# A change to a kernel

A Trainium2 kernel in raw Bass. Each change is traced through the code before it is run; then its result is given, and at the end why.

## The inputs

From the reference program:

~~~python
D_MODEL = 1024
BATCH = 1
SEQ = 512
DEPTH = 1
CHUNK = 64
N_PREV_CHUNKS = 8
HEAD_DIM = 64
N_HEADS_A = 8
REL_CLIP = 128
N_HEADS_B = 8
N_KV_B = 2
N_IDX_HEADS = 8
IDX_DIM = 64
TOPK_MAX = 256
Q_BLOCK = 128
ROPE_THETA = 500000.0
ROT_DIM = HEAD_DIM // 4
D_FF = 2816
EPS = 1e-6
WIDTH_A = N_HEADS_A * HEAD_DIM
WIDTH_B = N_HEADS_B * HEAD_DIM
WIDTH_KV_B = N_KV_B * HEAD_DIM
SPLIT_SIZES = (WIDTH_A, WIDTH_A, WIDTH_A,
               WIDTH_B, WIDTH_KV_B, WIDTH_KV_B,
               N_IDX_HEADS * IDX_DIM, IDX_DIM,
               N_IDX_HEADS,
               D_MODEL, D_MODEL)
D_IN = sum(SPLIT_SIZES)
N_MIXERS = 2
SB_HEADS = 16
SB_HEAD_DIM = D_MODEL // SB_HEADS
LRU_WIDTH = D_MODEL
LRU_BLOCKS = 16
LRU_BLOCK_W = LRU_WIDTH // LRU_BLOCKS
LRU_C = 8.0
CONV_W = 4
NORM_EPS = 1e-6
_drawn_inputs = setup_inputs
def setup_inputs(seed=0):
    out = dict(first_inputs(seed))
    for name, value in second_inputs(seed + 1).items():
        if name != "x":
            out[name + "_2"] = value
    return out
def setup_inputs(seed=0):
    import zlib
    import numpy as np
    out = dict(_drawn_inputs(seed))
    spreads = {}
    factors = {'n1_g': 4.362,
     'n2_g': 4.548,
     'rel_bias': 4.402,
     'n3_g': 6.512,
     'l0_ff1_norm_2': 6.249,
     'l0_mix_norm_2': 4.459,
     'l0_sb_q_norm_2': 8.0,
     'l0_sb_k_norm_2': 8.0,
     'l0_ff2_norm_2': 8.0}
    for name, (base, spread) in spreads.items():
        noise = np.random.default_rng([zlib.crc32(name.encode()), seed]).standard_normal(out[name].shape)
        drawn = base * np.exp(spread * noise) if base else spread * noise
        out[name] = __import__('jax').numpy.asarray(drawn.astype(out[name].dtype))
    for name, factor in factors.items():
        out[name] = (out[name] * factor).astype(out[name].dtype)
    return out
~~~

## The kernel

This version passes the check below. Parts that the changes do not touch are left out, as marked.

~~~python
from contextlib import ExitStack
import numpy as np
import concourse.bass as bass
from concourse import mybir
F32, F32R, BF16 = mybir.dt.float32, mybir.dt.float32r, mybir.dt.bfloat16
ACT, ALU = mybir.ActivationFunctionType, mybir.AluOpType
P = 128
TOK = 512
D = 1024
DT = D // P
FT = 2816 // P
QT = TOK // P
HD = 64
HEADS = 8
SB_HEADS = 16
CHUNK = 64
TOPK = min(256, TOK // 4)
EPS = 1e-6
NSLOT = 4
AHEAD = 2
UK = 8
DOWN = [(0, 8), (8, 16), (16, FT)]
UP_UNITS, DOWN_UNITS = 2 * FT, len(DOWN) * DT
PROJ_UNITS, GATE_UNITS, QKV_UNITS, OUT_UNITS = 23, 3 * DT, 3 * DT, DT
FFN_UNITS = UP_UNITS + DOWN_UNITS
U_FFN1 = 0
U_PROJ = U_FFN1 + FFN_UNITS
U_GATE = U_PROJ + PROJ_UNITS
U_OUT = U_GATE + GATE_UNITS
U_FFN2 = U_OUT + OUT_UNITS
U_FFN3 = U_FFN2 + FFN_UNITS
U_QKV = U_FFN3 + FFN_UNITS
U_SBO = U_QKV + QKV_UNITS
U_FFN4 = U_SBO + OUT_UNITS
UNITS = U_FFN4 + FFN_UNITS
FFN_BASE = [U_FFN1, U_FFN2, U_FFN3, U_FFN4]
FFN_RES, MIX_RES = [0, 2, 3, 5], [1, 4]
S_START, S_FFN1, S_MIX1, S_FINAL, S_FFN3, S_MIX2 = range(6)
T_START, T_FFN1, T_MIX1, T_FINAL, T_FFN3, T_MIX2 = range(6)
G_FINAL = 6
FFN_STAT = [S_START, S_MIX1, S_FINAL, S_MIX2]
FFN_INPUT = [T_START, T_MIX1, T_FINAL, T_MIX2]
KI, QI, KB, VB, QB, QA, KA, VA = range(8)
PROJ = [(KI, 0)] + [(what, t) for what in (QI, QA, KA, VA) for t in range(4)] + [
    (KB, 0), (VB, 0), (QB, 0), (QB, 1), (QB, 2), (QB, 3)]
PROJ_ALONE = 17
ROPE = [n for n, (what, _) in enumerate(PROJ) if what in (KI, QI, KB, QB)]
VALUES = [n for n, (what, _) in enumerate(PROJ) if what in (VA, VB)]
QUERY = (QI, QB, QA)
INDEX = [(i, h) for i in range(1, QT) for h in range(HEADS)]
INDEX_FROM, INDEX_EACH = 6, 3
ROUNDS = TOPK // 8
TOP_FROM, TOP_EACH = 9, 4
STEPS = [(br, i, h) for br in range(2) for i in range(QT) for h in range(HEADS)]
HALF = len(STEPS) // 2
GROUPS = 2 * QT
VALUE_BUFFER = (0, 2, 0, 2, 0)
LAST_STEP = len(STEPS) + 3
BETWEEN = len(PROJ) - PROJ_ALONE + 2 * DT
PROJ_STEPS = HALF - 2
def filled(m):
    if m < 0:
        return 0
    first = (len(PROJ) - PROJ_ALONE) * UK
    if m < PROJ_STEPS:
        return first * (m + 1) // PROJ_STEPS
    return first + 2 * DT * UK * (m + 1 - PROJ_STEPS) // (LAST_STEP + 1 - PROJ_STEPS)
STARTS = [next(m for m in range(LAST_STEP + 1) if filled(m) > UK * n) for n in range(BETWEEN)]
ENDS = [next(m for m in range(LAST_STEP + 1) if filled(m) >= UK * (n + 1)) for n in range(BETWEEN)]
FILL = [(10, 2), (10, 2)]
FAR = -1e30
OUTSIDE = -3.0e38
TAKEN = -3.2e38
TAKEN_BELOW = -3.1e38
def program(nc, weights, consts, consts_b, ropes, rel, gain_cols, head_gains, x, out):
    with ExitStack() as ctx:
        build(nc, ctx, weights, consts, consts_b, ropes, rel, gain_cols, head_gains, x, out)
def build(nc, ctx, weights, consts, consts_b, ropes, rel, gain_cols, head_gains, x, out):
    size = {F32: 4, F32R: 4, BF16: 2}
    fixed = [(nc.sbuf_base + 63) // 64 * 64]
    def place(name, shape, dt=F32, where=fixed):
        tensor = nc.alloc_sbuf_tensor_at(name, shape, dt, offset=where[0])
        where[0] += (int(np.prod(shape[1:])) * size[dt] + 31) // 32 * 32
        assert where[0] <= nc.sbuf_usable_end
        return tensor
    X = place("x_sb", [P, DT, TOK])
    xn_hi = place("xn_hi", [P, DT, TOK], F32R)
    xn_lo = place("xn_lo", [P, DT, TOK], F32R)
    raw = [place(f"raw{s}", [P, UK, P]) for s in range(NSLOT)]
    w_hi = [place(f"w_hi{s}", [P, UK, P], F32R) for s in range(NSLOT)]
    w_lo = [place(f"w_lo{s}", [P, UK, P], F32R) for s in range(NSLOT)]
    rstd = place("rstd", [P, TOK])
    ssq = place("ssq", [P, TOK])
    const = place("const", [P, 3, P])
    ident, mean_all, swap = (const[:, n, :] for n in range(3))
    const_r = place("const_r", [P, 3, P], F32R)
    mean_head_r, minus_upto_r, minus_ones_r = (const_r[:, n, :] for n in range(3))
    const_b = place("const_b", [P, 2, P], BF16)
    ident_b, far_b = const_b[:, 0, :], const_b[:, 1, :]
    gains = place("gains", [P, 7, DT])
# ... lines 101 to 139 left out
    def gate(j):
        return gates[:, (j + 12) % 16, :]
    width = [TOK - P * j for j in range(QT)]
    col = [0, width[0], width[0] + width[1] + width[3], width[0] + width[1]]
    SBW = sum(width)
# ... lines 145 to 157 left out
    PS = ctx.enter_context(nc.psum_tensor("ps", [P, 8, TOK], F32))
    ps_flat = PS[:, :, :].rearrange("p b n -> p (b n)")
    names = """hi_done lo_done unit_done consts_in to_round_in gains_in head_gains_in rope_in bias_in cols_ready
# ... lines 161 to 163 left out
        plain_made rope_scaled swap_done rope_sined rope_added
        wi_made ki_twice wt_turned wt_copied v_made v_turned v_copied
        idx_done relu_done idx_added score_ready top_found top_taken mask_ready bias_ready
        s_done s_biased p_made p_turned pt_copied pv_done inv_made o_normed o_turned o_hi_done
# ... lines 168 to 171 left out
    S = {name: ctx.enter_context(nc.semaphore(name)) for name in names}
    raw_landed = [ctx.enter_context(nc.semaphore(f"raw_landed{s}")) for s in range(NSLOT)]
    x_landed = [ctx.enter_context(nc.semaphore(f"x_landed{k}")) for k in range(DT)]
    def evacuated_1(n):
        what, t = PROJ[n]
        if n in ROPE:
            return S["rope_scaled"], ROPE.index(n) + 1
        if n in VALUES:
            return S["v_made"], VALUES.index(n) + 1
        return S["plain_made"], 1 + t + 4 * (what == KA)
    def evacuated_between(n):
        if n < len(PROJ) - PROJ_ALONE:
            return evacuated_1(PROJ_ALONE + n)
        return S["gate_in"], n + PROJ_ALONE - len(PROJ) + 1
    def unit_between(n):
        return U_PROJ + PROJ_ALONE + n
    def evacuated_2(n):
        t, c = divmod(n, 3)
        return (S["sv_made"], t + 1) if c == 2 else (S["qk_made"], 2 * t + c + 1)
# ... lines 191 to 193 left out
        def load(u, s):
            sp.dma_start(raw[s][:, :, :], weights[u]).then_inc(raw_landed[s], 16)
        def load_next(turn, s):
            sp.wait_ge(S["lo_done"], NSLOT * turn + (s + 1 - NSLOT))
            load(NSLOT * turn + s, s)
# ... lines 199 to 221 left out
        def rest(turn, s):
            pool.wait_ge(S["hi_done"], NSLOT * turn + (s + 1))
            nc.gpsimd.tensor_tensor(w_lo[s][:, :, :], raw[s][:, :, :], w_hi[s][:, :, :].bitcast(F32),
                                    ALU.subtract).then_inc(S["lo_done"], 1)
# ... lines 226 to 231 left out
    def _(pe):
        def unit(u, s, outs, tiles, before=None, start=True, stop=True, part=None):
            k0, k1 = part or (0, len(tiles))
            if k0 == 0:
                pe.wait_ge(S["lo_done"], u + 1)
            for k in range(k0, k1):
                hi, lo = tiles[k]
                if before:
                    before(k)
                opens = start and (k == 0 or outs[k] != outs[k - 1])
                ends = stop and (k == len(tiles) - 1 or outs[k] != outs[k + 1])
                to = PS[:, outs[k], :]
                pe.matmul(to, w_hi[s][:, k, :], hi, start=opens, stop=False)
                pe.matmul(to, w_hi[s][:, k, :], lo, start=False, stop=False)
                last = pe.matmul(to, w_lo[s][:, k, :], hi, start=False, stop=ends)
            if k1 == len(tiles):
                last.then_inc(S["unit_done"], 1)
        xn = [(xn_hi[:, k, :], xn_lo[:, k, :]) for k in range(DT)]
        def mean_square(stat):
            pe.wait_ge(S["ssq_done"], DT * (stat + 1))
            pe.matmul(PS[:, mean_bank(stat), :], mean_all, ssq[:, :], start=True, stop=True)\
              .then_inc(S["ms_done"], 1)
        def first_unit_waits(t, stat):
            def before(k):
                if k == DT - 1 and stat != S_START:
                    mean_square(stat)
                    if stat == S_FINAL:
                        pe.wait_ge(S["ssq2_done"], DT)
                        pe.matmul(PS[:, 5, :], mean_all, scratch[:, 0, :], start=True, stop=True)\
                          .then_inc(S["ms2_done"], 1)
                pe.wait_ge(S["xn_lo_done"], DT * t + k + 1)
            return before
        def ffn_up(n):
            def tile(F, j, before=None):
                u = FFN_BASE[n] + 2 * F
                for g in range(2):
                    unit(u + g, (FFN_BASE[n] + 2 * j + g) % NSLOT, [2 * j + g] * UK, xn, before if g == 0 else None)
            if n:
                pe.wait_ge(S["x_updated"], DT * FFN_RES[n])
            def first_mean(k):
                if k == 1:
                    pe.wait_ge(S["consts_in"], 32)
                    mean_square(S_START)
# ... lines 275 to 281 left out
            def body(it):
                for j in range(4):
                    pe.wait_ge(freed, 4 * it + (freed0 + j - 3))
                    for c, (k0, k1) in enumerate(kinds):
                        n_u = 4 * len(kinds)
                        at_unit = j * len(kinds) + c
                        unit(n_u * it + (u0 + at_unit), (u0 + at_unit) % NSLOT, [j] * (k1 - k0), tiles[k0:k1],
                             (lambda k, k0=k0: ready(k0 + k)) if j == 0 else None,
                             start=(c == 0), stop=(c == len(kinds) - 1))
            with pe.Fori(0, 2) as it:
                body(it)
        def ffn_down(n):
            def ready(k):
                if k == 0:
                    pe.wait_ge(S["h_lo_done"], FT * n + FT - 1)
                if k == FT - 1:
                    pe.wait_ge(S["h_lo_done"], FT * n + FT)
            pe.wait_ge(S["h_made"], FT * n + FT - 1)
            freed, freed0 = (S["x_updated"], DT * FFN_RES[n]) if n else (S["ssq_done"], DT * S_FFN1)
            residual(FFN_BASE[n] + UP_UNITS, DOWN,
                     [(h_hi[:, k, :], h_lo[:, k, :]) for k in range(FT)], ready, freed, freed0)
        def projection_1():
            pe.wait_ge(S["x_updated"], DT * (FFN_RES[0] + 1))
            for n in range(PROJ_ALONE):
                if n >= 4:
                    pe.wait_ge(*evacuated_1(n - 4))
                unit(U_PROJ + n, (U_PROJ + n) % NSLOT, [n % 4] * UK, xn,
                     first_unit_waits(T_FFN1, S_FFN1) if n == 0 else None)
                turn_1(n - 1)
                if n == 2:
                    pe.wait_ge(S["wi_made"], 1)
                    for i in range(QT):
                        last = pe.transpose(PS[:, 4, 8 * i:8 * i + 8],
                                            scratch[HD:HD + HEADS, 2, P * i:P * (i + 1)],
                                            ident[HD:HD + HEADS, HD:HD + HEADS])
                    last.then_inc(S["wt_turned"], 1)
                for m in index_steps(n):
                    i, h = INDEX[m]
                    if m == 0:
                        pe.wait_ge(S["rope_added"], 5)
                        pe.wait_ge(S["ki_twice"], 16)
                    if m == 1:
                        pe.wait_ge(S["rope_sined"], 5)
                    if m >= 2:
                        pe.wait_ge(S["relu_done"], m - 1)
                    r = HD * (h % 2)
                    pe.matmul(PS[:, 5 + m % 2, 0:P * (i + 1)], qi[r:r + HD, h // 2, P * i:P * (i + 1)],
                              ki[r:r + HD, 0:P * (i + 1)], start=True, stop=True).then_inc(S["idx_done"], 1)
            turn_1(PROJ_ALONE - 1)
        def turn_1(n):
            if n < 0:
                return
            if n in ROPE:
                k = ROPE.index(n)
                pe.wait_ge(S["rope_scaled"], k + 1)
                if k == 5:
                    pe.wait_ge(S["v_copied"], 4)
                elif k:
                    pe.wait_ge(S["rope_sined"], k)
                if k == 6:
                    pe.wait_ge(S["v_copied"], 5)
                pe.matmul(PS[:, 7, :], swap, scratch[:, 5, :], start=True, stop=True)\
                  .then_inc(S["swap_done"], 1)
            if n in VALUES:
                v = VALUES.index(n)
                pe.wait_ge(S["v_made"], v + 1)
                if v == 4:
                    pe.wait_ge(S["rope_sined"], 6)
                elif v:
                    pe.wait_ge(S["v_copied"], v)
                for i in range(QT):
                    last = pe.transpose(PS[:, 7, P * i:P * (i + 1)],
                                        scratch[:, VALUE_BUFFER[v], P * i:P * (i + 1)], ident)
                last.then_inc(S["v_turned"], 1)
        def between(m):
            for g in range(filled(m - 1), filled(m)):
                n, k = divmod(g, UK)
                u = unit_between(n)
                if k == 0 and n >= 2:
                    pe.wait_ge(*evacuated_between(n - 2))
                unit(u, u % NSLOT, [2 + n % 2] * UK, xn, part=(k, k + 1))
        def attention_1():
            pe.wait_ge(S["plain_made"], 8)
            pe.wait_ge(S["v_copied"], 4)
            pe.wait_ge(S["relu_done"], len(INDEX))
            for m in range(LAST_STEP + 1):
                if m < len(STEPS):
                    br, i, h = STEPS[m]
                    t, r = (h // 2, HD * (h % 2)) if br == 0 else (h % 4, HD * (h // 4))
                    q = (qa, qb)[br][r:r + HD, t, P * i:P * (i + 1)]
                    k = ka[r:r + HD, t, 0:P * (i + 1)] if br == 0 else kb[r:r + HD, 0:P * (i + 1)]
                    if br == 1 and i == 0 and h < 4:
                        pe.wait_ge(S["rope_added"], 7 + h)
                    if m >= 2:
                        pe.wait_ge(S["s_biased"], m - 1)
                    pe.matmul(PS[:, 4 + m % 2, 0:P * (i + 1)], q, k, start=True, stop=True)\
                      .then_inc(S["s_done"], 1)
                between(m)
                if 1 <= m <= len(STEPS):
                    n = m - 1
                    br, i, h = STEPS[n]
                    pe.wait_ge(S["p_made"], n + 1)
                    if n >= 1:
                        pe.wait_ge(S["pt_copied"], n)
                    for j in range(i + 1):
                        last = pe.transpose(PS[:, 6, P * j:P * (j + 1)],
                                            scratch[:, 2 + n % 2, P * j:P * (j + 1)], ident)
                    last.then_inc(S["p_turned"], 1)
                if 2 <= m < len(STEPS) + 2:
                    n = m - 2
                    br, i, h = STEPS[n]
                    group = n // HEADS
                    pe.wait_ge(S["pt_copied"], n + 1)
                    if h == 0 and group >= 2:
                        pe.wait_ge(S["o_lo_done"], group - 1)
                    if n == HALF:
                        pe.wait_ge(S["v_copied"], 5)
                    for j in range(i + 1):
                        v = va[:, j, HD * h:HD * (h + 1)] if br == 0 else vb[:, j, HD * (h // 4):HD * (h // 4 + 1)]
                        last = pe.matmul(PS[:, group % 2, HD * h:HD * (h + 1)],
                                         scratch[:, 4, P * j:P * (j + 1)], v,
                                         start=(j == 0), stop=(j == i))
                    last.then_inc(S["pv_done"], 1)
                if m % HEADS == 3 and m > HEADS:
                    g = m // HEADS - 1
                    pe.wait_ge(S["o_normed"], g + 1)
                    for c in range(4):
                        last = pe.transpose(PS[:, g % 2, P * c:P * (c + 1)],
                                            ssq[:, P * c:P * (c + 1)], ident)
                    last.then_inc(S["o_turned"], 1)
                if m - 2 in ENDS and ENDS.index(m - 2) < len(PROJ) - PROJ_ALONE:
                    turn_1(PROJ_ALONE + ENDS.index(m - 2))
        def merge():
            pe.wait_ge(S["o_lo_done"], GROUPS)
            o = [(o_hi[br][:, k, :], o_lo[br][:, k, :]) for br in range(2) for k in range(4)]
            for n in range(DT):
                b, u = 4 * (n % 2), U_GATE + 2 * DT + n
                if n >= 2:
                    pe.wait_ge(S["merged"], n - 1)
                unit(u, u % NSLOT, [b] * 4 + [b + 1] * 4, o)
        def mixer_out_1():
            pe.wait_ge(S["gate_in"], 2 * DT)
            pe.wait_ge(S["merged"], DT - 1)
            residual(U_OUT, [(0, DT)], [(m_hi[:, k, :], m_lo[:, k, :]) for k in range(DT)],
                     lambda k: pe.wait_ge(S["m_lo_done"], k + 1), S["x_updated"], DT * MIX_RES[0])
        def project(k0, k1):
            for g in range(k0, k1):
                n, k = divmod(g, UK)
                if k == 0 and n >= 2:
                    pe.wait_ge(*evacuated_2(n - 2))
                unit(U_QKV + n, (U_QKV + n) % NSLOT, [4 + n % 2] * UK, xn,
                     first_unit_waits(T_FFN3, S_FFN3) if n == 0 else None, part=(k, k + 1))
        def head_mean_square(t, c):
            pe.wait_ge(S["qk_sq_split"], 2 * t + c + 1)
            if t == 0 and c == 0:
                pe.wait_ge(S["rms_done"], S_FFN3 + 1)
            if t and c == 0:
                pe.wait_ge(S["sv_split"], t)
            if t and c == 1:
                pe.wait_ge(S["qk_ln"], 2 * t)
            pe.matmul(PS[:, 6 + c, :], mean_head_r, qk_sq[c][0][:, :], start=True, stop=False)
            pe.matmul(PS[:, 6 + c, :], mean_head_r, qk_sq[c][1][:, :], start=False, stop=True)\
              .then_inc(S["qk_ms"], 1)
        def turn_values(t):
            pe.wait_ge(S["sv_made"], t + 1)
            pe.wait_ge(S["qk_ln"], 2 * t + 1)
            for i in range(QT):
                last = pe.transpose(PS[:, 6, P * i:P * (i + 1)], scratch[:, 6, P * i:P * (i + 1)], ident)
            last.then_inc(S["sv_turned"], 1)
        def three(out, a, b, start):
            pe.matmul(out, a[0], b[0], start=start, stop=False, skip_group_check=True)
            pe.matmul(out, a[0], b[1], start=False, stop=False, skip_group_check=True)
            return pe.matmul(out, a[1], b[0], start=False, stop=True, skip_group_check=True)
        def stick_scores(h):
            r, b = HD * (h % 2), h // 2 % 2
            pe.wait_ge(S["qk_split"], 2 * (h // 2) + 2)
            if h:
                pe.wait_ge(S["w_done"], h)
            for j in range(QT):
                three(ps_flat[:, col[j]:col[j] + width[j]],
                      [k[r:r + HD, b, P * j:P * (j + 1)] for k in sb_k],
                      [q[r:r + HD, b, P * j:TOK] for q in sb_q], j < 3)
            for j in (0, 2):
                pe.matmul(ps_flat[:, col[j]:col[j] + P], ident_b, far_b,
                          start=False, stop=True, skip_group_check=True)
            apart = col[3] - col[1]
            two = ps_flat[:, col[1]:col[1] + 2 * apart].rearrange("p (b n) -> p b n", n=apart)[:, :, 0:P]
            pe.matmul(two, ident_b, far_b.unsqueeze(1).broadcast_to([P, 2, P]),
                      start=False, stop=True, skip_group_check=True).then_inc(S["z_done"], 1)
        def cumulate(h):
            pe.wait_ge(S["sp_split"], h + 1)
            for j in range(QT):
                for k in range(j, QT):
                    to = col[j] + P * (k - j)
                    for part in sp:
                        last = pe.matmul(ps_flat[:, to:to + width[k]], (minus_upto_r if k == j else minus_ones_r),
                                         part[:, col[k]:col[k] + width[k]],
                                         start=False, stop=True, skip_group_check=True)
            last.then_inc(S["cum_done"], 1)
        def weigh(h):
            pe.wait_ge(S["w_split"], h + 1)
            pe.wait_ge(S["sv_split"], h // 2 + 1)
            if h:
                pe.wait_ge(S["so_lo_done"], h)
            for j in range(QT):
                last = three(PS[:, 3, P * j:TOK], [v[:, h // 2 % 2, j, :] for v in sb_v],
                             [w[:, col[j]:col[j] + width[j]] for w in sb_w], j == 0)
            last.then_inc(S["sb_pv"], 1)
        so = [(so_hi[:, k, :], so_lo[:, k, :]) for k in range(DT)]
        def out_part(n, k0, k1):
            unit(U_SBO + n, (U_SBO + n) % NSLOT, [(n + 4) % 8] * DT, so,
                 lambda k: pe.wait_ge(S["so_lo_done"], 2 * k + 2), part=(k0, k1))
        def mixer_2():
            pairs = SB_HEADS // 2
            pe.wait_ge(S["x_updated"], DT * (FFN_RES[2] + 1))
            project(0, 2 * UK + 4)
            head_mean_square(0, 0)
            project(2 * UK + 4, 3 * UK)
            head_mean_square(0, 1)
            for h in range(SB_HEADS):
                t, odd = divmod(h, 2)
                at = (3 * (t + 1)) * UK + 12 * odd
                before, behind = FILL[odd]
                stick_scores(h)
                if t + 1 < pairs:
                    if odd:
                        project(at, at + before)
                    else:
                        project(at, at + 2)
                        turn_values(t)
                        project(at + 2, at + before)
                else:
                    if not odd:
                        turn_values(t)
                    if h == SB_HEADS - 2:
                        pe.wait_ge(*evacuated_2(3 * pairs - 1))
                    if h == SB_HEADS - 1:
                        pe.wait_ge(S["sv_split"], pairs)
                    out_part(2 * odd, 0, pairs - 2)
                    out_part(2 * odd + 1, 0, 3)
                if h:
                    weigh(h - 1)
                if odd and t + 1 < pairs:
                    head_mean_square(t + 1, 1)
                cumulate(h)
                if t + 1 < pairs:
                    project(at + before, at + before + behind)
                    if not odd:
                        head_mean_square(t + 1, 0)
                else:
                    out_part(2 * odd + 1, 3, pairs - 2)
            for n in range(2):
                out_part(n, pairs - 2, pairs - 1)
            weigh(SB_HEADS - 1)
            for n in range(2, 4):
                out_part(n, pairs - 2, pairs - 1)
            for n in range(4):
                out_part(n, pairs - 1, pairs)
            for n in range(4, DT):
                out_part(n, 0, DT)
        ffn_up(0)
        ffn_down(0)
        projection_1()
# ... lines 545 to 555 left out
    def _(act):
        def copy(dst, src):
            return nc.scalar.activation(dst, src, ACT.Copy)
        def round_weights(u, s, turn):
            act.wait_ge(raw_landed[s], 16 * turn + 16)
            if not (isinstance(u, int) and u < NSLOT):
                act.wait_ge(S["unit_done"], u + (1 - NSLOT))
            copy(w_hi[s][:, :, :], raw[s][:, :, :]).then_inc(S["hi_done"], 1)
        def ahead(u):
            if u + AHEAD < UNITS:
                round_weights(u + AHEAD, (u + AHEAD) % NSLOT, (u + AHEAD) // NSLOT)
        def ahead_in_loop(it, per, u0, j):
            v = u0 + j + AHEAD
            round_weights(per * it + v, v % NSLOT, (per // NSLOT) * it + v // NSLOT)
        def root_mean_square(stat):
            act.wait_ge(S["ms_done"], stat + 1)
            nc.scalar.activation(scratch[:, 6, :], PS[:, mean_bank(stat), :], ACT.Sqrt, bias=eps_col[:, 0:1])\
              .then_inc(S["rms_done"], 1)
            if stat == S_FINAL:
                act.wait_ge(S["m2_scaled"], 1)
                nc.scalar.activation(scratch[:, 5, :], scratch[:, 4, :], ACT.Sqrt, bias=eps_col[:, 0:1])\
                  .then_inc(S["rms2_done"], 1)
        def first_square(k):
            nc.scalar.activation(first_squares[:, k, :], X[:, k, :], ACT.Square).then_inc(S["sq_done"], 1)
        def square(k, b, stat, n_before):
            if not isinstance(n_before, int) or n_before >= 2:
                act.wait_ge(S["ssq_done"], n_before + (DT * stat - 1))
            nc.scalar.activation(scratch[:, 4 + b, :], X[:, k, :], ACT.Square).then_inc(S["sq_done"], 1)
            if stat == S_FINAL:
                act.wait_ge(S["ssq2_done"], n_before)
                nc.scalar.activation(scratch[:, 1, :], X[:, k, :], ACT.Square,
                                     scale=gains[:, G_FINAL, bass.ds(k, 1)]).then_inc(S["sq2_done"], 1)
        def round_input(k, t):
            nc.scalar.activation(xn_hi[:, k, :], X[:, k, :], ACT.Copy, scale=gains[:, t, bass.ds(k, 1)])\
              .then_inc(S["xn_hi_done"], 1)
# ... lines 591 to 602 left out
                    ahead(u + 1)
                f = FT * n + F if isinstance(F, int) else F + FT * n
                act.wait_ge(S["gate_scaled"], f + 1)
                nc.scalar.activation(scratch[:, j, :], scratch[:, j, :], ACT.Silu).then_inc(S["silu_done"], 1)
                act.wait_ge(S["h_made"], f + 1)
                copy(h_hi[:, F, :], scratch[:, 2 + j, :]).then_inc(S["h_hi_done"], 1)
            tile(0, 0, first=True)
            tile(1, 1)
            with act.Fori(1, FT // 2) as it:
                for j in range(2):
                    ahead_in_loop(it, 4, FFN_BASE[n], 2 * j)
                    ahead_in_loop(it, 4, FFN_BASE[n], 2 * j + 1)
                    tile(2 * it + j, j)
        def residual(u0, per, r, t, stat):
            with act.Fori(0, 2) as it:
                for j in range(4):
                    for c in range(per):
                        ahead_in_loop(it, 4 * per, u0, j * per + c)
                    tail(4 * it + j, j % 2, r, t, stat)
        def tail(k, b, r, t, stat):
            act.wait_ge(S["x_updated"], k + (DT * r + 1))
            square(k, b, stat, k)
            round_input(k, t)
        def projection_1():
            act.wait_ge(S["unit_done"], U_PROJ)
            act.dma_start(rope[:, :, :], ropes).then_inc(S["rope_in"], 16)
            runs = bass.AP(rel.tensor, 1, [[1, P], [rel.shape[1], HEADS], [1, TOK]])
            act.dma_start(bias[:, :, :], runs).then_inc(S["bias_in"], 16)
            for n in range(PROJ_ALONE):
                ahead(U_PROJ + n)
                if n == 0:
                    root_mean_square(S_FFN1)
                if n == 1:
                    act.wait_ge(S["rope_added"], 1)
                    act.dma_start(ki[HD:P, :], ki[0:HD, :]).then_inc(S["ki_twice"], 16)
                copy_values(n - 1)
                for m in index_steps(n):
                    i, h = INDEX[m]
                    act.wait_ge(S["idx_done"], m + 1)
                    if m >= 2:
                        act.wait_ge(S["idx_added"], m - 1)
                    nc.scalar.activation(scratch[:, (1, 4)[m % 2], 0:P * (i + 1)],
                                         PS[:, 5 + m % 2, 0:P * (i + 1)], ACT.Relu).then_inc(S["relu_done"], 1)
            copy_values(PROJ_ALONE - 1)
        def copy_values(n):
            if n not in VALUES:
                return
            v = VALUES.index(n)
            act.wait_ge(S["v_turned"], v + 1)
            dst = vb[:, :, :] if v == 4 else va[:, :, P * v:P * (v + 1)]
            copy(dst, PS[:, 7, :].rearrange("p (i n) -> p i n", i=QT)).then_inc(S["v_copied"], 1)
        def attention_1():
            for m in range(LAST_STEP + 1):
                if m in STARTS:
                    ahead(unit_between(STARTS.index(m)))
                if m < len(STEPS):
                    br, i, h = STEPS[m]
                    act.wait_ge(S["s_biased"], m + 1)
                    if m >= 2:
                        act.wait_ge(S["p_turned"], m - 1)
                    nc.scalar.activation(scratch[:, 2 + m % 2, 0:P * (i + 1)], scratch[:, 1, 0:P * (i + 1)],
                                         ACT.Exp, bias=row_neg_max[:, m:m + 1], scale=-1.0,
                                         accum_out=row_sum[:, m:m + 1]).then_inc(S["p_made"], 1)
                if 1 <= m <= len(STEPS):
                    n = m - 1
                    br, i, h = STEPS[n]
                    act.wait_ge(S["p_turned"], n + 1)
                    if n >= 1:
                        act.wait_ge(S["pv_done"], n)
                    copy(scratch[:, 4, 0:P * (i + 1)], PS[:, 6, 0:P * (i + 1)])\
                        .then_inc(S["pt_copied"], 1)
                if m % HEADS == 3 and m > HEADS:
                    g = m // HEADS - 1
                    br, i = g // QT, g % QT
                    act.wait_ge(S["o_turned"], g + 1)
                    copy(o_hi[br][:, :, P * i:P * (i + 1)], PS[:, g % 2, :].rearrange("p (c n) -> p c n", c=4))\
                        .then_inc(S["o_hi_done"], 1)
                if m - 3 in ENDS and ENDS.index(m - 3) < len(PROJ) - PROJ_ALONE:
                    copy_values(PROJ_ALONE + ENDS.index(m - 3))
        def merge():
            def sigmoids(n):
                for j in (2 * n, 2 * n + 1):
                    act.wait_ge(S["gate_in"], j + 1)
                    nc.scalar.activation(gate(j), gate(j), ACT.Sigmoid).then_inc(S["gate_sig"], 1)
            sigmoids(0)
            for n in range(DT):
                ahead(U_GATE + 2 * DT + n)
                if n + 1 < DT:
                    sigmoids(n + 1)
                act.wait_ge(S["merged"], n + 1)
                copy(m_hi[:, n, :], scratch[:, 5 + n % 2, :]).then_inc(S["m_hi_done"], 1)
        def mixer_2():
            pairs = SB_HEADS // 2
            def head_square(t, c):
                act.wait_ge(S["qk_made"], 2 * t + c + 1)
                nc.scalar.activation(scratch[:, 4 + c, :], scratch[:, c, :], ACT.Square)\
                  .then_inc(S["qk_sq_done"], 1)
                if t:
                    act.wait_ge(S["qk_ms"], 2 * t + c - 1)
                act.wait_ge(S["qk_sq_done"], 2 * t + c + 1)
                copy(qk_sq[c][0][:, :], scratch[:, 4 + c, :]).then_inc(S["qk_sq_hi"], 1)
            def head_rms(t, c):
                act.wait_ge(S["qk_ms"], 2 * t + c + 1)
                nc.scalar.activation(scratch[:, 4 + c, :], PS[:, 6 + c, :], ACT.Ln, bias=eps_col[:, 0:1])\
                  .then_inc(S["qk_ln"], 1)
                act.wait_ge(S["qk_ln"], 2 * t + c + 1)
                nc.scalar.activation(scratch[:, 4 + c, :], scratch[:, 4 + c, :], ACT.Exp, scale=-0.5)\
                  .then_inc(S["qk_inv"], 1)
            def round_values(t):
                act.wait_ge(S["sv_turned"], t + 1)
                copy(sb_v[0][:, t % 2, :, :], PS[:, 6, :].rearrange("p (i n) -> p i n", i=QT))\
                    .then_inc(S["sv_hi"], 1)
            def round_out(h):
                r = HD * (h % 2)
                act.wait_ge(S["sb_pv"], h + 1)
                copy(so_hi[r:r + HD, h // 2, :], PS[r:r + HD, 3, :]).then_inc(S["so_hi_done"], 1)
# ... lines 719 to 788 left out
    def _(dve):
        def multiply(dst, p, q):
            return nc.vector.tensor_tensor(dst, p, q, ALU.mult)
        def scale_two(dst, p, scalar, q):
            return nc.vector.scalar_tensor_tensor(dst, p, scalar, q, ALU.mult, ALU.mult)
        def reciprocal_rms(stat):
            dve.wait_ge(S["rms_done"], stat + 1)
            nc.vector.reciprocal(rstd[:, :], scratch[:, 6, :]).then_inc(S["rstd_ready"], 1)
            dve.wait_ge(S["rstd_ready"], stat + 1)
        def zero_ssq(stat):
            nc.vector.memset(ssq[:, :], 0.0).then_inc(S["ssq_zeroed"], 1)
            dve.wait_ge(S["ssq_zeroed"], stat + 1)
        def tail(k, b, t, stat):
            add_square(k, scratch[:, 4 + b, :], stat)
            split_input(k, t)
        def add_square(k, squares, stat):
            dve.wait_ge(S["sq_done"], k + (DT * stat + 1))
            if not (isinstance(k, int) and k + stat == 0):
                dve.wait_ge(S["ssq_done"], k + DT * stat)
            nc.vector.tensor_tensor(ssq[:, :], ssq[:, :], squares, ALU.add).then_inc(S["ssq_done"], 1)
            if stat == S_FINAL:
                dve.wait_ge(S["sq2_done"], k + 1)
                nc.vector.tensor_tensor(scratch[:, 0, :], scratch[:, 0, :], scratch[:, 1, :], ALU.add)\
                    .then_inc(S["ssq2_done"], 1)
        def split_input(k, t):
            dve.wait_ge(S["xn_hi_done"], k + (DT * t + 1))
            nc.vector.scalar_tensor_tensor(xn_lo[:, k, :], X[:, k, :], gains[:, t, bass.ds(k, 1)],
                                           xn_hi[:, k, :].bitcast(F32), ALU.mult, ALU.subtract)\
                .then_inc(S["xn_lo_done"], 1)
# ... lines 818 to 851 left out
            multiply(scratch[:, 4, :], scratch[:, 4, :], scratch[:, 6, :]).then_inc(S["m2_scaled"], 1)
            dve.wait_ge(S["rms2_done"], 1)
            nc.vector.reciprocal(scratch[:, 5, :], scratch[:, 5, :]).then_inc(S["r2_made"], 1)
            dve.wait_ge(S["r2_made"], 1)
            multiply(rstd[:, :], scratch[:, 5, :], scratch[:, 6, :]).then_inc(S["rstd_ready"], 1)
            dve.wait_ge(S["rstd_ready"], S_FINAL + 1)
        def residual(u0, per, factor, r, t, stat):
            if stat is not None:
                zero_ssq(stat)
            if stat == S_FINAL:
                nc.vector.memset(scratch[:, 0, :], 0.0).then_inc(S["ssq2_zeroed"], 1)
                dve.wait_ge(S["ssq2_zeroed"], 1)
            with dve.Fori(0, 2) as it:
                for j in range(4):
                    update(4 * it + j, j, 4 * per * it + (u0 + per * (j + 1)), factor, r, t, stat, j % 2)
        def update(k, bank, units, factor, r, t, stat, b):
            dve.wait_ge(S["unit_done"], units)
            nc.vector.scalar_tensor_tensor(X[:, k, :], PS[:, bank, :], factor, X[:, k, :],
                                           ALU.mult, ALU.add).then_inc(S["x_updated"], 1)
            if stat is not None:
                dve.wait_ge(S["x_updated"], k + (DT * r + 1))
                tail(k, b, t, stat)
        def evacuate(dst, bank, factor):
            if factor == 1.0:
                return multiply(dst, PS[:, bank, :], rstd[:, :])
            return scale_two(dst, PS[:, bank, :], factor, rstd[:, :])
        def evacuate_1(n):
            what, t = PROJ[n]
            bank = n % 4 if n < PROJ_ALONE else 2 + (n - PROJ_ALONE) % 2
            factor = HD ** -0.5 if what in QUERY else 1.0
            dve.wait_ge(S["unit_done"], U_PROJ + n + 1)
            if what == KI:
                r = slice(HD, HD + HEADS)
                scale_two(scratch[r, 2, :], PS[r, bank, :], HEADS ** -0.5, rstd[r, :]).then_inc(S["wi_made"], 1)
            if n in ROPE:
                k = ROPE.index(n)
                rows = rope_rows(n)
                evacuate(scratch[:, 5, :], bank, factor).then_inc(S["rope_scaled"], 1)
                dve.wait_ge(S["rope_scaled"], k + 1)
                multiply(rope_out(n), scratch[rows, 5, :], rope[rows, 0, :])
            elif n in VALUES:
                v = VALUES.index(n)
                if v >= 2:
                    dve.wait_ge(S["v_turned"], v - 1)
                evacuate(scratch[:, VALUE_BUFFER[v], :], bank, factor).then_inc(S["v_made"], 1)
            else:
                evacuate((qa if what == QA else ka)[:, t, :], bank, factor).then_inc(S["plain_made"], 1)
        def rope_rows(n):
            return slice(0, HD if PROJ[n][0] == KI else P)
        def rope_out(n):
            what, t = PROJ[n]
            return {KI: ki[0:HD, :], QI: qi[:, t, :], KB: kb[:, :], QB: qb[:, t, :]}[what]
        def finish_rope(n):
            if n not in ROPE:
                return
            k = ROPE.index(n)
            rows = rope_rows(n)
            dve.wait_ge(S["swap_done"], k + 1)
            multiply(scratch[rows, 6, :], PS[rows, 7, :], rope[rows, 1, :]).then_inc(S["rope_sined"], 1)
            dve.wait_ge(S["rope_sined"], k + 1)
            nc.vector.tensor_tensor(rope_out(n), rope_out(n), scratch[rows, 6, :], ALU.add)\
                .then_inc(S["rope_added"], 1)
        def projection_1():
            reciprocal_rms(S_FFN1)
            nc.vector.memset(mask[0][:, :], 0.0).then_inc(S["mask_ready"], 1)
            dve.wait_ge(S["bias_in"], 16)
            nc.vector.memset(bias[0:CHUNK, :, 0:CHUNK], FAR).then_inc(S["bias_ready"], 1)
            dve.wait_ge(S["mask_ready"], 1)
            nc.vector.memset(mask[0][0:CHUNK, CHUNK:P], FAR).then_inc(S["mask_ready"], 1)
            dve.wait_ge(S["rope_in"], 16)
            for n in range(PROJ_ALONE):
                if n - 1 in ROPE and n in ROPE:
                    finish_rope(n - 1)
                    evacuate_1(n)
                else:
                    evacuate_1(n)
                    finish_rope(n - 1)
                if n == 2:
                    dve.wait_ge(S["wt_turned"], 1)
                    nc.vector.tensor_copy(w_tok, PS[:, 4, 0:32]).then_inc(S["wt_copied"], 1)
                for m in index_steps(n):
                    add_index(m)
                for k in range(TOP_EACH * (n - TOP_FROM), TOP_EACH * (n - TOP_FROM + 1)):
                    if k >= 0:
                        select(k)
        def add_index(m):
            i, h = INDEX[m]
            W = P * (i + 1)
            relu = scratch[:, (1, 4)[m % 2], 0:W]
            weight = w_tok[:, 8 * i + h:8 * i + h + 1]
            dve.wait_ge(S["relu_done"], m + 1)
            if m == 0:
                dve.wait_ge(S["wt_copied"], 1)
            if h == 0:
                nc.vector.tensor_scalar(mask[i][:, :], relu, weight, None, ALU.mult).then_inc(S["idx_added"], 1)
            else:
                dve.wait_ge(S["idx_added"], m)
                nc.vector.scalar_tensor_tensor(mask[i][:, :], relu, weight, mask[i][:, :],
                                               ALU.mult, ALU.add).then_inc(S["idx_added"], 1)
            if h == HEADS - 1:
                dve.wait_ge(S["idx_added"], m + 1)
                nc.vector.memset(mask[i][0:CHUNK, W - CHUNK:W], OUTSIDE).then_inc(S["score_ready"], 1)
        def select(k):
            i, eight = 1 + k // ROUNDS, top8[:, 8 * (k % 2):8 * (k % 2) + 8]
            if k % ROUNDS == 0:
                dve.wait_ge(S["score_ready"], i)
            if k:
                dve.wait_ge(S["top_taken"], k)
            nc.vector.max(eight, mask[i][:, :]).then_inc(S["top_found"], 1)
            dve.wait_ge(S["top_found"], k + 1)
            nc.vector.match_replace(mask[i][:, :], eight, mask[i][:, :], TAKEN).then_inc(S["top_taken"], 1)
            if k % ROUNDS == ROUNDS - 1:
                dve.wait_ge(S["top_taken"], k + 1)
                nc.vector.tensor_scalar(mask[i][:, :], mask[i][:, :], TAKEN_BELOW, FAR, ALU.is_gt, ALU.mult)\
                    .then_inc(S["mask_ready"], 1)
        def attention_1():
            taken = TOP_EACH * (PROJ_ALONE - TOP_FROM)
            for m in range(LAST_STEP + 2):
                if m < len(STEPS):
                    br, i, h = STEPS[m]
                    W = P * (i + 1)
                    dve.wait_ge(S["s_done"], m + 1)
                    if m == 0:
                        dve.wait_ge(S["bias_ready"], 1)
                    if br == 1 and h == 0:
                        dve.wait_ge(S["mask_ready"], 2 + i)
                    if m >= 1:
                        dve.wait_ge(S["p_made"], m)
                    add = bias[:, h, W - 1::-1] if br == 0 else mask[i][:, :]
                    nc.vector.tensor_tensor_reduce(scratch[:, 1, 0:W], PS[:, 4 + m % 2, 0:W], add,
                                                   -1.0, -FAR, ALU.add, ALU.min,
                                                   row_neg_max[:, m:m + 1]).then_inc(S["s_biased"], 1)
                if m - 1 in ENDS:
                    n = ENDS.index(m - 1)
                    if n < len(PROJ) - PROJ_ALONE:
                        evacuate_1(PROJ_ALONE + n)
                    else:
                        j = n + PROJ_ALONE - len(PROJ)
                        dve.wait_ge(S["unit_done"], unit_between(n) + 1)
                        evacuate(gate(j), 2 + n % 2, 1.0).then_inc(S["gate_in"], 1)
                if m - 3 in ENDS and ENDS.index(m - 3) < len(PROJ) - PROJ_ALONE:
                    finish_rope(PROJ_ALONE + ENDS.index(m - 3))
                if m % HEADS == 1 and m > HEADS:
                    g = m // HEADS - 1
                    dve.wait_ge(S["p_made"], HEADS * (g + 1))
                    nc.vector.reciprocal(row_inv, row_sum[:, HEADS * g:HEADS * (g + 1)]).then_inc(S["inv_made"], 1)
                    dve.wait_ge(S["inv_made"], g + 1)
                    dve.wait_ge(S["pv_done"], HEADS * (g + 1))
                    if g:
                        dve.wait_ge(S["o_turned"], g)
                    multiply(ssq[:, :].rearrange("p (h d) -> p h d", h=HEADS),
                             PS[:, g % 2, :].rearrange("p (h d) -> p h d", h=HEADS),
                             row_inv.unsqueeze(2).broadcast_to([P, HEADS, HD])).then_inc(S["o_normed"], 1)
                if m % HEADS == 4 and m > HEADS:
                    g = m // HEADS - 1
                    br, i = g // QT, g % QT
                    dve.wait_ge(S["o_hi_done"], g + 1)
                    nc.vector.tensor_tensor(o_lo[br][:, :, P * i:P * (i + 1)],
                                            PS[:, g % 2, :].rearrange("p (c n) -> p c n", c=4),
                                            o_hi[br][:, :, P * i:P * (i + 1)].bitcast(F32), ALU.subtract)\
                        .then_inc(S["o_lo_done"], 1)
                if taken < ROUNDS * (QT - 1):
                    select(taken)
                    taken += 1
        def merge():
            for n in range(DT):
# ... lines 1018 to 1030 left out
            def make(t, c):
                n = 3 * t + c
                dve.wait_ge(S["unit_done"], U_QKV + n + 1)
                if c == 2:
                    if t:
                        dve.wait_ge(S["sv_turned"], t)
                    evacuate(scratch[:, 6, :], 4 + n % 2, 1.0).then_inc(S["sv_made"], 1)
                else:
                    evacuate(scratch[:, c, :], 4 + n % 2, 1.0).then_inc(S["qk_made"], 1)
            def split_squares(t, c):
                dve.wait_ge(S["qk_sq_hi"], 2 * t + c + 1)
                nc.vector.tensor_tensor(qk_sq[c][1][:, :], scratch[:, 4 + c, :], qk_sq[c][0][:, :].bitcast(F32),
                                        ALU.subtract).then_inc(S["qk_sq_split"], 1)
# ... lines 1044 to 1053 left out
            def split_values(t):
                dve.wait_ge(S["sv_hi"], t + 1)
                hi, lo = (part[:, t % 2, :, :] for part in sb_v)
                nc.vector.tensor_tensor(lo, PS[:, 6, :].rearrange("p (i n) -> p i n", i=QT), hi.bitcast(F32),
                                        ALU.subtract).then_inc(S["sv_split"], 1)
            def split_out(h):
                r = HD * (h % 2)
                dve.wait_ge(S["so_hi_done"], h + 1)
                nc.vector.tensor_tensor(so_lo[r:r + HD, h // 2, :], PS[r:r + HD, 3, :],
                                        so_hi[r:r + HD, h // 2, :].bitcast(F32), ALU.subtract)\
                    .then_inc(S["so_lo_done"], 1)
# ... lines 1065 to 1141 left out
def mean_bank(stat):
    return 7 if stat == S_FFN3 else 4
def index_steps(n):
    first = INDEX_EACH * (n - INDEX_FROM)
    return range(max(first, 0), max(min(first + INDEX_EACH, len(INDEX)), 0))
def _units(w, width=P):
    k, n = w.shape
    return w.reshape(k // P, P, n // P, P).transpose(2, 1, 0, 3)
def _ffn_units(w_in, w_out):
    up = _units(w_in).reshape(2, FT, P, UK, P).transpose(1, 0, 2, 3, 4).reshape(UP_UNITS, P, UK, P)
    down = np.pad(_units(w_out), ((0, 0), (0, 0), (0, len(DOWN) * UK - FT), (0, 0)))
    down = down.reshape(DT, P, len(DOWN), UK, P).transpose(0, 2, 1, 3, 4).reshape(DOWN_UNITS, P, UK, P)
    return [up, down]
def _mixer_units(w_in, w_a, w_b, w_out):
    width = HEADS * HD
    cut = np.cumsum([width, width, width, width, 2 * HD, 2 * HD, width, HD, HEADS, D])
    qa, ka, va, qb, kb, vb, qi, ki, wi, ga, gb = np.split(w_in, cut, axis=1)
    qb = qb.reshape(D, 2, 4, HD).transpose(0, 2, 1, 3).reshape(D, width)
    ki = np.pad(np.concatenate([ki, wi], axis=1), ((0, 0), (0, P - HD - HEADS)))
    proj = [_units(np.ascontiguousarray(w)) for w in (ki, qi, qa, ka, va, kb, vb, qb)]
    both = np.concatenate([_units(w_a), _units(w_b)], axis=2)
    gate = np.stack([_units(np.ascontiguousarray(ga)), _units(np.ascontiguousarray(gb))], axis=1)
    return proj + [gate.reshape(2 * DT, P, UK, P), both, _units(w_out)]
def _constants():
    rows, cols = np.arange(P)[:, None], np.arange(P)[None, :]
# ... lines 1167 to 1182 left out
def kernel(**inputs):
# ... lines 1184 to 1190 left out
    streams += _ffn_units(i["l0_ff1_w_in_2"], i["l0_ff1_w_out_2"])
    qkv = _units(i["l0_sb_w_qkv_2"]).reshape(3, DT, P, UK, P).transpose(1, 0, 2, 3, 4)
    streams += [qkv.reshape(QKV_UNITS, P, UK, P), _units(i["l0_sb_w_o_2"])]
    streams += _ffn_units(i["l0_ff2_w_in_2"], i["l0_ff2_w_out_2"])
    gain = np.stack([i["n1_g"][0], i["n2_g"][0], i["n3_g"][0], i["l0_ff1_norm_2"], i["l0_mix_norm_2"],
# ... lines 1196 to 1211 left out
    args = [nc.dram_tensor(name, v.shape, mybir.dt.from_np(v.dtype), kind="ExternalInput").ap()
            for name, v in arrays.items()]
    args.append(nc.dram_tensor("out_t", (P, DT, TOK), F32, kind="ExternalOutput").ap())
# ... lines 1215 to 1219 left out
~~~

## The check

Each version is built for the chip and then run in the instruction-level simulator with its race detector on. The run must end, and the outputs must be finite and agree with the reference within bounds. A version can fail by a data race, a semaphore race, a deadlock, NaN or inf, wrong values, a read of memory that it has not written, or a refusal by the build. The simulator fills memory that was never written with NaN and refuses most reads of bytes that still belong to an earlier tile.

## Change 1, to the kernel above

~~~diff
--- before.py
+++ after.py
@@ -50,11 +50,11 @@
 INDEX = [(i, h) for i in range(1, QT) for h in range(HEADS)]
 INDEX_FROM, INDEX_EACH = 6, 3
 ROUNDS = TOPK // 8
-TOP_FROM, TOP_EACH = 9, 4
+TOP_FROM, TOP_EACH = 8, 4
 STEPS = [(br, i, h) for br in range(2) for i in range(QT) for h in range(HEADS)]
 HALF = len(STEPS) // 2
 GROUPS = 2 * QT
-VALUE_BUFFER = (0, 2, 0, 2, 0)
+VALUE_BUFFER = (2, 0, 2, 0, 0)
 LAST_STEP = len(STEPS) + 3
 BETWEEN = len(PROJ) - PROJ_ALONE + 2 * DT
 PROJ_STEPS = HALF - 2
@@ -327,7 +327,6 @@
                     r = HD * (h % 2)
                     pe.matmul(PS[:, 5 + m % 2, 0:P * (i + 1)], qi[r:r + HD, h // 2, P * i:P * (i + 1)],
                               ki[r:r + HD, 0:P * (i + 1)], start=True, stop=True).then_inc(S["idx_done"], 1)
-            turn_1(PROJ_ALONE - 1)
         def turn_1(n):
             if n < 0:
                 return
@@ -362,7 +361,6 @@
                 unit(u, u % NSLOT, [2 + n % 2] * UK, xn, part=(k, k + 1))
         def attention_1():
             pe.wait_ge(S["plain_made"], 8)
-            pe.wait_ge(S["v_copied"], 4)
             pe.wait_ge(S["relu_done"], len(INDEX))
             for m in range(LAST_STEP + 1):
                 if m < len(STEPS):
@@ -377,6 +375,8 @@
                     pe.matmul(PS[:, 4 + m % 2, 0:P * (i + 1)], q, k, start=True, stop=True)\
                       .then_inc(S["s_done"], 1)
                 between(m)
+                if m == 0:
+                    turn_1(PROJ_ALONE - 1)
                 if 1 <= m <= len(STEPS):
                     n = m - 1
                     br, i, h = STEPS[n]
@@ -394,8 +394,8 @@
                     pe.wait_ge(S["pt_copied"], n + 1)
                     if h == 0 and group >= 2:
                         pe.wait_ge(S["o_lo_done"], group - 1)
-                    if n == HALF:
-                        pe.wait_ge(S["v_copied"], 5)
+                    if n in (0, HALF):
+                        pe.wait_ge(S["v_copied"], 5 if n else 4)
                     for j in range(i + 1):
                         v = va[:, j, HD * h:HD * (h + 1)] if br == 0 else vb[:, j, HD * (h // 4):HD * (h // 4 + 1)]
                         last = pe.matmul(PS[:, group % 2, HD * h:HD * (h + 1)],
@@ -494,10 +494,11 @@
         def mixer_2():
             pairs = SB_HEADS // 2
             pe.wait_ge(S["x_updated"], DT * (FFN_RES[2] + 1))
-            project(0, 2 * UK + 4)
+            project(0, 2 * UK + 3)
             head_mean_square(0, 0)
-            project(2 * UK + 4, 3 * UK)
+            project(2 * UK + 3, 2 * UK + 5)
             head_mean_square(0, 1)
+            project(2 * UK + 5, 3 * UK)
             for h in range(SB_HEADS):
                 t, odd = divmod(h, 2)
                 at = (3 * (t + 1)) * UK + 12 * odd
@@ -643,7 +644,6 @@
                         act.wait_ge(S["idx_added"], m - 1)
                     nc.scalar.activation(scratch[:, (1, 4)[m % 2], 0:P * (i + 1)],
                                          PS[:, 5 + m % 2, 0:P * (i + 1)], ACT.Relu).then_inc(S["relu_done"], 1)
-            copy_values(PROJ_ALONE - 1)
         def copy_values(n):
             if n not in VALUES:
                 return
@@ -663,6 +663,8 @@
                     nc.scalar.activation(scratch[:, 2 + m % 2, 0:P * (i + 1)], scratch[:, 1, 0:P * (i + 1)],
                                          ACT.Exp, bias=row_neg_max[:, m:m + 1], scale=-1.0,
                                          accum_out=row_sum[:, m:m + 1]).then_inc(S["p_made"], 1)
+                if m == 0:
+                    copy_values(PROJ_ALONE - 1)
                 if 1 <= m <= len(STEPS):
                     n = m - 1
                     br, i, h = STEPS[n]
@@ -892,7 +894,7 @@
             elif n in VALUES:
                 v = VALUES.index(n)
                 if v >= 2:
-                    dve.wait_ge(S["v_turned"], v - 1)
+                    dve.wait_ge(S["v_turned"], 4 if v == 4 else v - 1)
                 evacuate(scratch[:, VALUE_BUFFER[v], :], bank, factor).then_inc(S["v_made"], 1)
             else:
                 evacuate((qa if what == QA else ka)[:, t, :], bank, factor).then_inc(S["plain_made"], 1)
@@ -931,8 +933,8 @@
                     nc.vector.tensor_copy(w_tok, PS[:, 4, 0:32]).then_inc(S["wt_copied"], 1)
                 for m in index_steps(n):
                     add_index(m)
-                for k in range(TOP_EACH * (n - TOP_FROM), TOP_EACH * (n - TOP_FROM + 1)):
-                    if k >= 0:
+                if TOP_FROM <= n < PROJ_ALONE - 1:
+                    for k in range(TOP_EACH * (n - TOP_FROM), TOP_EACH * (n - TOP_FROM + 1)):
                         select(k)
         def add_index(m):
             i, h = INDEX[m]
@@ -965,7 +967,7 @@
                 nc.vector.tensor_scalar(mask[i][:, :], mask[i][:, :], TAKEN_BELOW, FAR, ALU.is_gt, ALU.mult)\
                     .then_inc(S["mask_ready"], 1)
         def attention_1():
-            taken = TOP_EACH * (PROJ_ALONE - TOP_FROM)
+            taken = TOP_EACH * (PROJ_ALONE - 1 - TOP_FROM)
             for m in range(LAST_STEP + 2):
                 if m < len(STEPS):
                     br, i, h = STEPS[m]
~~~

### Trace

1. The diff in order.
 - `TOP_FROM` 9 to 8: `select` rounds, `mask[i]`, `top8`.
 - `VALUE_BUFFER` (0,2,0,2,0) to (2,0,2,0,0): scratch slots 0 and 2.
 - `turn_1(PROJ_ALONE - 1)` leaves PE's projection and enters attention at m == 0, after `between(m)`: bank 7, `v_turned`.
 - The entry wait `v_copied` 4 moves to n == 0 of the PV step.
 - `mixer_2` on PE: the prologue is cut at 19, 21 and 24 pieces, with `head_mean_square(0, 1)` after 21: banks 6 and 7.
 - ACT: `copy_values(16)` moves behind the first Exp.
 - DVE: value 4 waits for `v_turned` 4; selects run for n = 8..15; `taken` is recomputed.

2. Indices. `PROJ` holds KI at 0, QI 1-4, QA 5-8, KA 9-12, VA 13-16, KB 17, VB 18, QB 19-22. So `VALUES` = [13,14,15,16,18], and `turn_1(16)` is value 3.

3. Selects. `TOPK` = 128, so `ROUNDS` = 16. Does select(0) at n = 8 find its scores? `index_steps(8)` is 6..8, and add_index(7) increments `score_ready` to 1 earlier on the same queue. k = 16 comes at n = 12 and needs score_ready 2, from m = 15 at n = 11. The last projection select is k = 31 at n = 15. `taken` = 4*(17-1-8) = 32, equal to the old 4*8. Rounds 32..47 need score_ready 3, from m = 23 at n = 13. The final one runs at attention m = 15, and the mask_ready 5 that it makes is first wanted in branch 1, i = 3. The lower bound in `if TOP_FROM <= n` replaces the old `k >= 0`. No round is lost or repeated.

4. Do the earlier selects race on the masks? At n = 8 DVE also starts add_index(8), which writes `mask[2]`; the selects touch `mask[1]`. Each `max` follows `score_ready` or `top_taken` k, and `match_replace` follows `top_found` k+1. They wait only on DVE's own results, so they can delay PE and ACT but add no cycle.

5. Value buffers in projection. v0 at n = 13 fills scratch 2. Its earlier content is wi, rows 64..71, read by PE's transposes at n = 2; DVE has passed `wt_turned` 1. v1 fills scratch 0. v2 fills scratch 2 after `v_turned` 1, so v0 is read. v3 fills scratch 0 after `v_turned` 2, so v1 is read. v4 fills scratch 0 again and needs v3 read, which is v_turned 4: `4 if v == 4 else v - 1`. The old expression would have given 3. The new one suffices.

6. Scratch 2 against the first Exp. ACT at m = 0 writes scratch[:, 2], which held v2. PE reads v2 in turn_1(15). ACT's `copy_values(15)`, in its n = 16 trip, waited for `v_turned` 3. The value still unread at that moment is v3, and it sits in scratch 0, which attention uses for neither scores (1), probabilities (2, 3), their transpose (4) nor rope (5, 6). This is what the buffer swap permits.

7. PE's attention entry without `v_copied` 4. Score 0 goes to bank 4, last read by DVE's copy to `w_tok`. DVE waited `wt_copied` in add_index(0), n = 6, and only later raises `plain_made` to 8 (n = 12), on which PE waits. Score 1 goes to bank 5, and the p transposes to bank 6; `relu_done` 24 frees both. The qa and ka reads are covered by plain_made 8.

8. Bank 0 held projection 16 and takes PV group 0 at m = 2. Is DVE's read of it finished? turn_1(16) at m = 0 waits `v_made` 4, and v_made 4 is that evacuation. Bank 1 held unit 13, v_made 1. `between` starts in bank 2: filled(0) = 48//62 = 0, filled(1) = 1, so the first piece is at m = 1; bank 2 held unit 14, covered by v_made 2. Bank 3 held 15, covered by v_made 3.

9. Bank 7. turn_1(16) waits `v_copied` 3 before overwriting v2's transpose. The next writer is turn_1(17): ENDS[0] is the first m with 48(m+1)//62 >= 8, m = 10, so it runs at m = 12 with `v_copied` 4 waited in k == 5. ACT's read is complete.

10. Deadlock at the seam. PE m = 0 issues score 0, then waits v_made 4 and v_copied 3. DVE reaches v_made 4 at n = 16 needing unit_done and v_turned 2; ACT reaches v_copied 3 in its n = 16 trip. Then DVE biases score 0 on `s_done` 1, ACT makes the Exp, then waits v_turned 4, already issued by PE without any need for the Exp. PE m = 1 waits p_made 1, which ACT issues before that copy. DVE m = 1 waits p_made 1. PE m = 2 waits v_copied 4 through `5 if n else 4`, after ACT's copy. No cycle.

11. First PV reads all of va for head 0, written by v0's copy; waiting 4 covers heads 6 and 7 too, since the wait comes before every branch-0 PV. At n = 32 the wait is 5. ACT's order of later copies is unchanged.

12. Scratch 0 for v4: evacuated at m = 21 (ENDS[1] = 20), turned at m = 22 after v_made 5 and `rope_sined` 6. v_turned 4 is long past, so the wait blocks nothing.

13. Mixer 2 prologue. Unit 0 is pieces 0..7, unit 1 is 8..15, unit 2 is 16..23. The first mean square moves from 20 to 19 pieces, the second from 24 to 21. The second waits `qk_sq_split` 2 while unit 2 is unfinished. Would DVE or ACT need unit 2 first? `make(0, 2)` waits unit_done U_QKV+3; if DVE ran it before `split_squares(0, 1)`, PE would block for ever. ACT's `ahead(U_QKV + 4)` waits the same count. Both call orders are in left-out lines of mixer_2.

14. The steady state gives evidence. For pair t+1, odd steps project to 12+10 = 22 of 24 pieces, then call `head_mean_square(t + 1, 1)`. In the passing code the third unit of that pair is unfinished there too, so for later pairs both engines must produce the second split before needing unit 2. That does not prove t = 0, but one shared order per pair is the natural arrangement. No printed line shows a cycle.

15. Banks there: mean squares go to 6 and 7, projections to 4 and 5. Bank 7 held the FFN3 mean, read by the root; `rms_done` S_FFN3+1 is waited in (0,0), which still precedes (0,1). `part` ranges stay contiguous, 0..19..21..24, `lo_done` is taken at k0 == 0, and unit_done is raised at piece 23. The accumulation in bank 4 of unit 2 is interrupted only by matmuls in other banks, so its written bits survive: the Trainium skill's PSUM page limits a clear to the bank written.

16. Weighing. The value-3 move closes on all sides; its riskiest access is v4's overwrite of scratch 0, closed by `4 if v == 4`. The remaining doubt is the unseen t = 0 order in mixer_2, whose failure would be a deadlock. The forecast is a pass.

Verdict before the run: it passes the check (chance of passing: 84 in 100).

### Result

The version passed the check.

## Why change 1 passed

A near version failed with a data race:

~~~text
RaceCondition: Single-core race (core 0)
WRITE(scratch_76) without proper synchronization with prior op READ(scratch_76) which is PE instruction #2044, but this WRITE is only synchronized with PE instructions through #2040.
Prior Instruction I-1347 :  PE Matmult wait:S[v_copied]>=3 out=[dt.float32@ps_set+3584:[[4096, 128], [1, 128]]] in=[dt.float32@const_66_set:[[384, 128], [1, 128]], dt.float32@scratch_76_set+1024:[[3584, 128], [1, 128]]] start_tensor_calc=True stop_tensor_calc=True is_transpose=True tile_size=(128, 128) tile_position=(0, 0) 
[cut]
~~~

From that version to this one:

~~~diff
--- before.py
+++ after.py
@@ -55,5 +55,5 @@
 HALF = len(STEPS) // 2
 GROUPS = 2 * QT
-VALUE_BUFFER = (0, 2, 0, 2, 0)
+VALUE_BUFFER = (2, 0, 2, 0, 0)
 LAST_STEP = len(STEPS) + 3
 BETWEEN = len(PROJ) - PROJ_ALONE + 2 * DT
@@ -895,5 +895,5 @@
                 v = VALUES.index(n)
                 if v >= 2:
-                    dve.wait_ge(S["v_turned"], v - 1)
+                    dve.wait_ge(S["v_turned"], 4 if v == 4 else v - 1)
                 evacuate(scratch[:, VALUE_BUFFER[v], :], bank, factor).then_inc(S["v_made"], 1)
             else:
~~~

The easiest place to break is ACT's first Exp, which writes `scratch[:, 2 + m % 2, 0:P * (i + 1)]`, slot 2 at m = 0. It waits only for `s_biased` 1. That follows score 0, which PE issues before the moved `turn_1(PROJ_ALONE - 1)`.

In the near version `VALUE_BUFFER` was (0, 2, 0, 2, 0), so value 3 lay in slot 2 while PE transposed it. The message names a transpose with `wait:S[v_copied]>=3`, input `scratch_76_set+1024` (slot 2, at 512 elements a slot) and output `ps_set+3584` (bank 7). That is value 3's first transpose. The writer is cut off; it is likely this Exp. PE #2040 is likely score 0: the three matmuls of one `between(0)` piece then lead to #2044.

`VALUE_BUFFER = (2, 0, 2, 0, 0)` puts value 3 in slot 0. Slot 2 then holds value 2, whose read ended before ACT's `copy_values(15)` passed `v_turned` 3. Values 3 and 4 now share slot 0, and `4 if v == 4 else v - 1` states that order.

The rule comes from the message: a write needs synchronization with the earlier read on another engine. In the old kernel ACT's `copy_values(PROJ_ALONE - 1)` stood before attention and waited for `v_turned` 4.

On a chip. No chip run of this version is shown, and a pass in the simulator leaves that open.

The trace in hindsight. The forecast was right. Step 6 decided it, and it names the hazard that the near version met.

False steps:
- Step 8, "filled(0) = 48//62 = 0": `PROJ_STEPS` is 32 - 2 = 30, so filled(0) = 48//30 = 1 and the first piece is at m = 0. Bank 2 is still free, by `v_made` 2 in turn_1(14).
- Step 9, "m = 10, so it runs at m = 12": ENDS[0] is 4, so it runs at 6.
- Step 11, "reads all of va for head 0": at i = 0 only j = 0 is read.
- Step 12, "evacuated at m = 21 (ENDS[1] = 20), turned at m = 22": ENDS[1] is 9, so 10 and 11.

Steps 13 and 14 rested on left-out mixer_2 lines; the pass settles that doubt for the simulator, with no deadlock at t = 0.

To carry over. When a transpose moves past the start of the next phase, take the buffer it reads and check each other engine's first write to that slot for a wait that covers the transpose itself, since a wait on an earlier PE instruction does not cover it.
